# A change to a kernel

A Trainium2 kernel in Tile for eight cores. Each change is traced through the code before it is run; then its result is given, and at the end why.

## The inputs

From the reference program:

~~~python
D_MODEL = 1024
BATCH = 1
SEQ = 512
DEPTH = 1
GDN_HEADS = 8
GDN_HEAD_DIM = 128
GDN_WIDTH = GDN_HEADS * GDN_HEAD_DIM
CONV_WIDTH = 4
GDN_CHUNK = 64
FOX_HEADS = 16
FOX_HEAD_DIM = 64
FOX_WIDTH = FOX_HEADS * FOX_HEAD_DIM
FOX_BLOCK = 128
D_FF = -(-8 * D_MODEL // (3 * 256)) * 256
EPS = 1e-6
IN_SPLITS = (
    GDN_WIDTH, GDN_WIDTH, GDN_WIDTH,
    GDN_WIDTH,
    GDN_HEADS, GDN_HEADS,
    FOX_WIDTH, FOX_WIDTH, FOX_WIDTH,
    FOX_HEADS,
    FOX_WIDTH,
    D_MODEL, D_MODEL,
)
D_IN = sum(IN_SPLITS)
kernel_name = "hybrid_gdn_fox_gated_merge"
_drawn_inputs = setup_float32
def setup_float32(seed: int = 0) -> dict:
    key = jax.random.key(0)
    ks = jax.random.split(key, 20)
    f32 = jnp.float32
    def dense(k, fan_in, fan_out):
        return jax.random.normal(k, (DEPTH, fan_in, fan_out), f32) * fan_in ** -0.5
    def gain(k, n):
        return 1.0 + 0.02 * jax.random.normal(k, (DEPTH, n), f32)
    x = jax.random.normal(ks[0], (BATCH, SEQ, D_MODEL), f32)
    dt = jnp.exp(jax.random.uniform(ks[5], (DEPTH, GDN_HEADS), f32,
                                    minval=np.log(1e-3), maxval=np.log(1e-1)))
    return {
        "x": x,
        "norm_mix_w": gain(ks[1], D_MODEL),
        "w_in": dense(ks[2], D_MODEL, D_IN),
        "conv_w": jax.random.normal(ks[3], (DEPTH, CONV_WIDTH, 3 * GDN_WIDTH), f32) * CONV_WIDTH ** -0.5,
        "a_log": jnp.log(jax.random.uniform(ks[4], (DEPTH, GDN_HEADS), f32, minval=1.0, maxval=16.0)),
        "dt_bias": dt + jnp.log(-jnp.expm1(-dt)),
        "gdn_norm_w": gain(ks[6], GDN_HEAD_DIM),
        "fox_f_bias": jax.random.uniform(ks[7], (DEPTH, FOX_HEADS), f32, minval=1.0, maxval=4.0),
        "w_branch_a": dense(ks[8], GDN_WIDTH, D_MODEL),
        "w_branch_b": dense(ks[9], FOX_WIDTH, D_MODEL),
        "w_out": dense(ks[10], D_MODEL, D_MODEL),
        "norm_ffn_w": gain(ks[11], D_MODEL),
        "w_gate": dense(ks[12], D_MODEL, D_FF),
        "w_up": dense(ks[13], D_MODEL, D_FF),
        "w_down": dense(ks[14], D_FF, D_MODEL),
        "norm_final_w": 1.0 + 0.02 * jax.random.normal(ks[15], (D_MODEL,), f32),
    }
def setup_float32(seed=0):
    import zlib
    import numpy as np
    out = dict(_drawn_inputs(seed))
    spreads = {}
    factors = {'norm_mix_w': 4.354, 'gdn_norm_w': 8.0, 'norm_ffn_w': 13.378, 'norm_final_w': 8.189}
    for name, (base, spread) in spreads.items():
        noise = np.random.default_rng([zlib.crc32(name.encode()), seed]).standard_normal(out[name].shape)
        drawn = base * np.exp(spread * noise) if base else spread * noise
        out[name] = __import__('jax').numpy.asarray(drawn.astype(out[name].dtype))
    for name, factor in factors.items():
        out[name] = (out[name] * factor).astype(out[name].dtype)
    return out
def setup_inputs():
    return {k: jnp.asarray(v).astype(jnp.bfloat16) for k, v in setup_float32(0).items()}
~~~

## The kernel

This version passes the check below. Parts that the changes do not touch are left out, as marked.

~~~python
import numpy as np
import ml_dtypes
from concourse import mybir, bass
AF = mybir.ActivationFunctionType
OP = mybir.AluOpType
BF = mybir.dt.bfloat16
F32 = mybir.dt.float32
AX = ("core_a", "core_b", "hbm")
GRP = [list(range(8))]
def input_shard_spec():
    return {
        "w_gate": (None, None, AX),
        "w_up": (None, None, AX),
        "w_down": (None, AX, None),
        "a_log": (None, AX),
        "dt_bias": (None, AX),
        "fox_f_bias": (None, AX),
    }
def _consts():
    i = np.arange(128)
    ident = np.eye(128)
    triu = (i[:, None] <= i[None, :]).astype(np.float32)
    sl = (i[:, None] > i[None, :]).astype(np.float32)
    cm = np.where(i[None, :] > i[:, None], -1e30, 0.0)
    masks = []
    for b in (1, 2, 4, 8, 16, 32, 64):
        j, c = i[:, None], i[None, :]
        m = (j // (2 * b) == c // (2 * b)) & ((c // b) % 2 == 1) & ((j // b) % 2 == 0)
        masks.append(m.astype(np.float32))
    big = np.stack([triu, sl, cm] + masks, 1).reshape(128, -1)
    return ident.astype(ml_dtypes.bfloat16), big.astype(ml_dtypes.bfloat16)
def kernel(tc, ins, outs):
    nc = tc.nc
    x = ins["x"][0]
    out = outs[0][0]
    w = ins["w_in"][0]
    V, A, PE, G = nc.vector, nc.scalar, nc.tensor, nc.gpsimd
    c_id, c_big = _consts()
    t_id = nc.inline_tensor(c_id, name="c_id")
    t_big = nc.inline_tensor(c_big, name="c_big")
    pid = nc.sync.partition_id()
    def mm(o, l, r, start, stop, tr=False):
        return PE.matmul(o, l, r, start=start, stop=stop, skip_group_check=True, is_transpose=tr or None)
    def act(o, i, f, **k):
        return A.activation(o, i, f, **k)
    def table(name):
        A.preload_act_table_set(name)
    NLE, EXP = "natural_log_exp_and_others", "exp_and_others"
    ET = mybir.EngineType
    with tc.sbuf_pool(name="sb", bufs=1) as sb, tc.psum_pool(name="ps", bufs=1) as ps, \
            tc.manual_schedule(engines={ET.PE, ET.Activation, nc.vector.engine, nc.sync.engine}):
        def T(shape, dt, name, tag=None, bufs=None):
            tag = tag or SHARE.get(name)
            if tag is None:
                return sb.tile(shape, dt, name=name)
            return sb.tile(shape, dt, name=name, tag=tag, bufs=bufs or 1)
        SHARE = {}
        for tag, names in (
                ("xt1", "rb0"), ("xt2", "rb1"),
                ("w_k", "dn00"), ("w_v", "dn01"), ("wo", "dn10"), ("w_z", "dn11"),
                ("w_fq", "rd00"), ("w_fk", "rd01"), ("wa", "rd10"), ("w_fo", "rd11"),
                ("cb0", "junk1 HT00"), ("cb1", "junk3 HT01"), ("kq", "junk0"), ("uw", "junk2"),
                ("L3", "fw10"), ("L4", "fw11"), ("L5", "rso0"), ("L6", "rso1"), ("xt3", "HT11"), ("th_k", "thz"), ("th_v", "tho"), ("egb", "sq_q"),
                ("L0", "gu01"), ("L1", "gu10"), ("L2", "gu12"),
                ("diag", "eg"), ("pad_k", "pkb"), ("pad_v", "eb"), ("pad_q", "ea"), ("PT", "fall0"), ("wb", "fall1"), ("xt0", "HT10")):
            for n in [tag] + names.split():
                SHARE[n] = tag
        _n = [0]
        def _nm(a):
            _n[0] += 1
            return f"{a}{_n[0]}"
        def P(tag, shape, dt=F32):
            _n[0] += 1
            return ps.tile(shape, dt, name=f"{tag}{_n[0]}", tag=tag, bufs={"tu": 2, "w": 1, "y": 2, "x": 3}[tag])
        zero = T([128, 512], BF, "zero")
        V.memset(zero[:], 0.0)
        eps = T([128, 2], F32, "eps")
        V.memset(eps[:, 0:1], 1e-6)
        V.memset(eps[:, 1:2], 5.12e-10)
        ones = T([128, 128], BF, "ones")
        V.memset(ones[:], 1.0)
        ones1k = T([128, 128], BF, "ones1k")
        V.memset(ones1k[:], 1.0 / 1024)
        ones128 = T([128, 128], BF, "ones128")
        V.memset(ones128[:], 1.0 / 128)
        half4 = T([128, 4], F32, "half4")
        V.memset(half4[:], -0.5)
        sgn = T([128, 4, 4], F32, "sgn")
        V.memset(sgn[:], -1.0)
        V.memset(sgn[:, :, 0:1], 1.0)
        coef = T([128, 4], F32, "coef")
        V.memset(coef[:], -1.0)
        cwr = T([128, 128], BF, "cwr")
        nfr = T([128, 128], BF, "nfr")
        nrow = T([128, 128], BF, "nrow")
        bias4 = T([128, 4], BF, "bias4")
        V.memset(bias4[:], 0.0)
        warm = P("w", [128, 512])
        def keep_warm(n):
            for _ in range(n):
                mm(warm[:], zero[:, 0:128], zero[:], True, True)
        table(NLE)
        xt = [T([128, 1024], BF, f"xt{i}") for i in range(4)]
        ident = T([128, 128], BF, "ident")
        big = T([128, 10, 128], BF, "big")
        alog = T([128, 1], BF, "alog")
        w4 = T([128, 8, 4], BF, "w4")
        apid = nc.scalar.partition_id()
        nc.scalar.dma_start(out=nrow[0:8, :], in_=ins["norm_mix_w"][0].rearrange("(k p) -> k p", p=128))
        for c in (1, 2, 0):
            nc.scalar.dma_start(out=cwr[4 * c:4 * c + 4, :], in_=ins["conv_w"][0][:, bass.ds(apid * 128 + 1024 * c, 128)])
        nc.gpsimd.dma_start(out=bias4[:, 0:1], in_=ins["dt_bias"][0:1, 0:1].partition_broadcast(128))
        nc.gpsimd.dma_start(out=bias4[:, 2:4], in_=ins["fox_f_bias"][0:1, 0:2].partition_broadcast(128))
        nc.gpsimd.dma_start(out=alog[:], in_=ins["a_log"][0:1, 0:1].partition_broadcast(128))
        nc.gpsimd.dma_start(out=nfr[0:8, :], in_=ins["norm_ffn_w"][0].rearrange("(k p) -> k p", p=128))
        nc.gpsimd.dma_start(out=nfr[8:16, :], in_=ins["norm_final_w"].rearrange("(k p) -> k p", p=128))
        nc.gpsimd.dma_start(out=nfr[16:17, :], in_=ins["gdn_norm_w"][0:1, :])
        for i in range(2):
            nc.sync.dma_start(out=xt[i][:], in_=x[i * 128:(i + 1) * 128, :])
        nc.sync.dma_start(out=ident[:], in_=t_id[:, :])
        for i in range(2, 4):
            nc.sync.dma_start(out=xt[i][:], in_=x[i * 128:(i + 1) * 128, :])
        ws = {}
        def load_w(name, off):
            t = T([128, 8, 128], BF, "w_" + name)
            nc.sync.dma_start(out=t[:], in_=w[:, bass.ds(pid * 128 + off, 128)].rearrange("(k p) c -> p k c", p=128))
            ws[name] = t
        load_w("k", 1024)
        load_w("fk", 5136)
        nc.sync.dma_start(out=w4[:, :, 0:1], in_=w[:, bass.ds(pid + 4096, 1)].rearrange("(k p) c -> p k c", p=128))
        nc.sync.dma_start(out=w4[:, :, 1:2], in_=w[:, bass.ds(pid + 4104, 1)].rearrange("(k p) c -> p k c", p=128))
        nc.sync.dma_start(out=w4[:, :, 2:4], in_=w[:, bass.ds(pid * 2 + 7184, 2)].rearrange("(k p) c -> p k c", p=128))
        nc.sync.dma_start(out=big[:].rearrange("p a b -> p (a b)"), in_=t_big[:, :])
        load_w("v", 2048)
        load_w("q", 0)
        load_w("fq", 4112)
        load_w("z", 3072)
        load_w("fv", 6160)
        load_w("fo", 7200)
        xm = T([128, 1024], BF, "xm")
        V.memset(xm[64:128, :], 0.0)
        wa = T([128, 8, 1024], BF, "wa")
        wb = T([128, 8, 1024], BF, "wb")
        wo = T([128, 8, 1024], BF, "wo")
        wg = T([128, 8, 384], BF, "wg")
        wu = T([128, 8, 384], BF, "wu")
        wd = T([128, 3, 1024], BF, "wd")
        V.memset(wg[:, :, 352:384], 0.0)
        V.memset(wu[:, :, 352:384], 0.0)
        V.memset(wd[96:128, 2, :], 0.0)
        TRIU, SL, CM = big[:, 0, :], big[:, 1, :], big[:, 2, :]
        MASK = [big[:, 3 + i, :] for i in range(7)]
        keep_warm(9)
        xn = [T([128, 2, 8, 128], BF, f"xn{i}") for i in range(2)]
        xnT = [xn[i // 2][:, i % 2, :, :] for i in range(4)]
        ssx = T([128, 4], F32, "ssx")
        lnx = T([128, 4], F32, "lnx")
        ssv = T([128, 2], F32, "ssv")
        rsx = T([128, 4], F32, "rsx")
        cols = T([128, 40], F32, "cols")
        nmw, cwc, nfw, nlw, gnw = cols[:, 0:8], cols[:, 8:20], cols[:, 20:28], cols[:, 28:36], cols[:, 36:37]
        pcl = P("tu", [128, 40])
        mm(pcl[:, 0:8], nrow[0:8, :], ident[0:8, 0:8], True, True)
        def flat(t):
            return t[:].rearrange("p a b -> p (a b)")
        def bcol(c, k, n=128):
            return c.unsqueeze(2).to_broadcast([128, k, n])
        pkh = [P("y", [128, 2, 128]) for _ in range(2)]
        def k_tile(i):
            for k in range(8):
                mm(pkh[i // 2][:, i % 2, :], ws["k"][:, k, :], xnT[i][:, k, :], i % 2 == 0 and k == 0, k == 7)
        dgs = []
        def x_scale(i):
            junk = T([128, 1024], BF, f"junk{i}")
            if i < 2:
                act(junk[:, 0:512], xt[i][:, 0:512], AF.Square, accum_out=ssx[:, i:i + 1])
                V.tensor_tensor_reduce(junk[:, 512:1024], xt[i][:, 512:1024], xt[i][:, 512:1024], 1.0 / 1024, 1e-6, OP.mult, OP.add, accum_out=ssv[:, i:i + 1])
            else:
                act(junk[:], xt[i][:], AF.Square, accum_out=ssx[:, i:i + 1])
            act(lnx[:, i:i + 1], ssx[:, i:i + 1], AF.Ln, scale=1.0 / 1024, bias=ssv[:, i:i + 1] if i < 2 else eps[:, 0:1])
            act(rsx[:, i:i + 1], lnx[:, i:i + 1], AF.Exp, scale=-0.5)
        def x_diag(i):
            dg = T([128, 128], BF, f"dg{i}", "dg", 2)
            V.tensor_scalar(dg[:], ident[:], rsx[:, i:i + 1], None, OP.mult)
            dgs.append(dg)
        def x_tr(i):
            pts = [P("x" if i % 2 == 0 else "tu", [128, 4, 128]) for _ in range(2)]
            for hh in range(2):
                for k in range(4):
                    mm(pts[hh][:, k, :], xt[i][:, (4 * hh + k) * 128:(4 * hh + k + 1) * 128], dgs[i][:], k == 0, True)
            return pts
        def x_ev(i, pts, hh, on_act):
            if on_act:
                for k in range(4):
                    act(xnT[i][:, 4 * hh + k, :], pts[hh][:, k, :], AF.Copy, scale=nmw[:, 4 * hh + k:4 * hh + k + 1])
            else:
                V.tensor_tensor(xnT[i][:, 4 * hh:4 * hh + 4, :], pts[hh][:], bcol(nmw[:, 4 * hh:4 * hh + 4], 4), OP.mult)
        pads = {}
        for name in ("k", "v", "q"):
            pads[name] = T([128, 3 + 512], BF, "pad_" + name)
            V.memset(pads[name][:, 0:3], 0.0)
        gt = T([128, 4, 4], F32, "gt")
        beta = T([128, 4], F32, "beta")
        gtri = T([128, 4, 128], BF, "gtri")
        ghl = T([128, 2, 4, 4], BF, "ghl")
        def g_tile(i):
            for k in range(8):
                mm(pg[:, i, :], xnT[i][:, k, :], w4[:, k, :], i == 0 and k == 0, k == 7)
# ... lines 209 to 255 left out
        VV = [T([128, 4, 128], BF, f"V{h}") for h in range(2)]
# ... lines 257 to 265 left out
        def proj_chunks(name, p, swap=False):
            for i in range(4):
                for k in range(8):
                    l, r = (xnT[i][:, k, :], ws[name][:, k, :]) if swap else (ws[name][:, k, :], xnT[i][:, k, :])
                    mm(p[:, i, :], l, r, i == 0 and k == 0, k == 7)
                if i < 3:
                    yield 0.55
# ... lines 273 to 300 left out
        def load_gu(t, nm):
            for h in range(2):
                nc.sync.dma_start(out=t[:, 4 * h:4 * h + 4, 0:352], in_=ins[nm][0][512 * h:512 * h + 512, :].rearrange("(k p) c -> p k c", p=128))
        def gdn():
# ... lines 305 to 314 left out
            def kconv(h):
                pc = P("tu", [128, 2, 128])
                for j in range(4):
                    mm(flat(pc), diag[:, 4 + j, :], pad[:, 256 * h + j:256 * h + j + 256], j == 0, j == 3)
                pcs.append(pc)
# ... lines 320 to 350 left out
            for h in range(2):
                nc.sync.dma_start(out=xm[32 * h:32 * h + 32, :], in_=x[bass.ds(pid * 32 + 256 * h, 32), :])
            for t, nm in ((wb, "w_branch_b"), (wa, "w_branch_a"), (wo, "w_out")):
                for k in range(8):
# ... lines 355 to 368 left out
            L = [None] + [T([128, 4, 128], BF, f"L{lv}") for lv in range(1, 7)]
# ... lines 370 to 383 left out
            TU = [P("tu", [128, 4, 128]) for _ in range(2)]
# ... lines 385 to 390 left out
            for lv in range(1, 7):
                last = lv == 6
                Ys = [None, None]
                def ystage(g):
                    cur = TUs[g][(lv - 1) % 2]
                    pY = P("y", [128, 2, 128])
                    for c in range(2):
                        mm(pY[:, c, :], L[lv][:, 2 * g + c, :], cur[:, c, :], c == 0, True)
                    Y = T([128, 2, 128], BF, f"Y{lv}_{g}", f"Y{g}", 2)
                    (V.tensor_copy if g == 0 else A.copy)(Y[:], pY[:])
                    Ys[g] = Y
                def tstage(g):
                    cur, nxt, Y = TUs[g][(lv - 1) % 2], TUs[g][lv % 2], Ys[g]
                    for c in range(2):
                        if not last:
                            mm(TU[g][:, c, :], cur[:, 2 + c, :], Y[:, c, :], False, True)
                        mm(TU[g][:, 2 + c, :], Y[:, c, :], cur[:, 2 + c, :], False, True)
                    o = 2 if last else 0
                    (A.copy if g == 0 else V.tensor_copy)(nxt[:, o:4, :], TU[g][:, o:4, :])
# ... lines 410 to 414 left out
        FILL = 0.8
# ... lines 416 to 425 left out
        live = {}
        done = set()
        def proj(name, swap=False):
            def g():
                p = live[name] = P("x", [128, 4, 128])
                yield from proj_chunks(name, p, swap)
                yield 0.55
            return g
        def pad_ev(name):
            return lambda: A.copy(pads[name][:, 3:], flat(live[name]))
        def conv(s, name):
            def g():
                pc = live["c" + name] = P("x", [128, 512])
                for j in range(4):
                    mm(pc[:], diag[:, s * 4 + j, :], pads[name][:, j:j + 512], j == 0, j == 3)
                yield 1.05
            return g
        def conv_ev(name):
            th = T([128, 512], BF, "th_" + name)
            def s1():
                act(th[:], live["c" + name][:], AF.Tanh, scale=0.5)
            def s2():
                o = c2[name] = T([128, 4, 128], BF, "c2_" + name)
                V.scalar_tensor_tensor(flat(o), th[:], 1.0, live["c" + name][:], OP.add, OP.mult)
            return s1, s2
        def trans(nm):
            def g():
                p = live["t" + nm] = P("w", [128, 4, 128], BF)
                for n in range(4):
                    mm(p[:, n, :], c2[nm][:, n, :], ident[:], True, True, tr=True)
                yield 0.27
            return g
        def pk_ev():
            V.scalar_tensor_tensor(hrinv[:], sk[:], 0.5, rk[:], OP.mult, OP.mult)
            V.tensor_tensor(br[:], beta[:], rk[:], OP.mult)
            V.tensor_tensor(esr[:], ecol[:, 1, :], rk[:], OP.mult)
            G.tensor_tensor(dTm[:], dT[:], TRIU.unsqueeze(1).to_broadcast([128, 4, 128]), OP.mult)
            V.tensor_tensor(vk[:, :, 1, :], live["tk"][:], bcol(ecol[:, 0, :], 4), OP.mult)
        def pk_ev2():
            V.tensor_tensor(kq[:, :, 0, :], live["tk"][:], bcol(esr[:], 4), OP.mult)
        def pv_ev():
            V.tensor_tensor(vk[:, :, 0, :], live["tv"][:], bcol(hrinv[:], 4), OP.mult)
            done.add("v")
        def pe():
            p = live["e"] = P("w", [128, 4, 128])
            mm(p[:], ones[:], gtri[:], True, True)
            yield 0.27
        def pe_ev():
            act(egb[:], live["e"][:], AF.Exp)
            G.tensor_tensor(qe[:], c2["q"][:], egb[:], OP.mult)
            G.tensor_tensor(sq_q[:], flat(c2["q"]), flat(c2["q"]), OP.mult)
            done.add("e")
        def pqk():
            p = live["qk"] = P("w", [128, 4, 128])
            for n in range(4):
                mm(p[:, n, :], c2["k"][:, n, :], c2["q"][:, n, :], n == 0, True)
            yield 0.27
        def pqk_ev(ns):
            def f():
                for n in ns:
                    V.scalar_tensor_tensor(kq[:, n, 1, :], live["qk"][:, n, :], rk[:, n:n + 1], dTm[:, n, :], OP.mult, OP.mult)
                if 3 in ns:
                    done.add("qk")
            return f
        fkT = T([128, 512], BF, "fkT")
        def fk_ev():
            A.copy(fkT[:], flat(live["fk"]))
        def fq_ev():
            p = live["fq"]
            act(fq[0][0:64, :], flat(p)[0:64], AF.Copy, scale=0.125)
            act(fq[1][64:128, :], flat(p)[64:128], AF.Copy, scale=0.125)
        def fv_ev():
            p = live["fv"]
            for h in range(2):
                A.copy(VV[h][:, :, 64 * h:64 * h + 64], p[:, :, 64 * h:64 * h + 64])
        def z_ev():
            live["thz"] = T([128, 512], BF, "thz")
            act(live["thz"][:], flat(live["z"]), AF.Tanh, scale=0.5)
        def z_ev2():
            V.scalar_tensor_tensor(zz[:], live["thz"][:], 1.0, flat(live["z"]), OP.add, OP.mult)
            done.add("z")
        def fo_ev():
            tho = live["tho"] = T([128, 512], BF, "tho")
            act(tho[:], flat(live["fo"]), AF.Tanh, scale=0.5)
        pkb = T([128, 8, 64], BF, "pkb")
        pkm = T([128, 8, 2, 64], BF, "pkm")
        pka = T([128, 8, 64], BF, "pka")
        def m_ev(i, name):
            def f():
                act(pkm[:, :, i, :].rearrange("p s (h f) -> p h s f", h=2), flat(live[name]).rearrange("p (h s f) -> p h s f", h=2, s=8), AF.Tanh, scale=0.5)
            return f
        def pipe(items):
            pend = []
            def step():
                for e in list(pend):
                    e.pop(0)()
                    if not e:
                        pend.remove(e)
            def run(it):
                g, *evs = it
                inner = evs.pop() if isinstance(evs[-1], dict) else {}
                for i, c in enumerate(g()):
                    step()
                    yield c
                    if i in inner:
                        yield from run(inner[i])
                pend.append(evs)
            for it in items:
                yield from run(it)
                if it is items[-1]:
                    while pend:
# ... lines 537 to 540 left out
        PT = T([128, 2, 4, 512], BF, "PT")
        pms = {}
        def fS(n):
            W = 128 * (n + 1)
            def g():
                if W <= 256:
                    st = P("x", [128, 2, 256])
                for h in range(2):
                    s = st[:, h, :] if W <= 256 else P("x", [128, 512])[:]
                    live["s", h] = s
                    mm(s[:, 0:W], fq[h][:, n * 128:n * 128 + 128], fkT[:, 0:W], h == 0 or W > 256, False)
                    mm(s[:, n * 128:W], ident[:], CM, False, True)
                yield 0.3 + 0.135 * n
            sos = {}
            def s1():
                for h in range(2):
                    s = live["s", h]
                    so = sos[h] = T([128, 512], F32, f"so{h}{n}", "so", 2)
                    V.tensor_tensor_reduce(so[:, 0:W], s[:, 0:W], cb[h][:, 0:W], -1.0, 1e30, OP.add, OP.min, accum_out=nmx[:, h, n:n + 1])
            def s2():
                for h in range(2):
                    Pm = pms[h, n] = T([128, 512], BF, f"P{h}{n}", "Pm", 4)
                    act(Pm[:, 0:W], sos[h][:, 0:W], AF.Exp, scale=-1.0, bias=nmx[:, h, n:n + 1], accum_out=sm[:, h, n:n + 1])
            def s3():
                for h in range(2):
                    V.reciprocal(rsm[:, h, n:n + 1], sm[:, h, n:n + 1])
                    V.tensor_scalar(pms[h, n][:, 0:W], pms[h, n][:, 0:W], rsm[:, h, n:n + 1], 0.5, OP.mult, OP.mult)
                done.add(("P", n))
            return (g, s1, s2, s3) if n < 1 else (g, s1, s2, lambda: None, s3)
        def fP(n):
            W = 128 * (n + 1)
            def g():
                assert ("P", n) in done
                pp = live["pp", n] = P("w", [128, 2, 4, 128], BF)
                for h in range(2):
                    for m in range(n + 1):
                        mm(pp[:, h, m, :], pms[h, n][:, m * 128:m * 128 + 128], ident[:], True, True, tr=True)
                yield 0.14 * (n + 1)
            def ev():
                A.copy(PT[:, :, 0:n + 1, n * 128:n * 128 + 128], live["pp", n][:, :, 0:n + 1, :])
            return g, ev
        def fV(half):
            q0 = 256 * half
            def g():
                pob = live["pob", half] = P("x", [128, 256])
                todo = [(h, m) for m in range(2 * half + 2) for h in range(2)]
                for i, (h, m) in enumerate(todo):
                    if half and i in (3, 6):
                        yield 0.3
# ... lines 590 to 593 left out
                if half:
                    bcast(live["cc"], 0, eb[:], pkb[:], "a2a")
                yield 0.4 + 0.4 * half
            return g
# ... lines 598 to 600 left out
        S = [None] + [T([128, 128], BF, f"S{i}") for i in (1, 2, 3)]
        oa = [pka[:, :, 32 * h:32 * h + 32] for h in range(2)]
        def gdn_uw(half):
            yield from gate("v")
            n0 = 2 * half
            for c in range(2):
# ... lines 607 to 615 left out
        def gate(*names):
            while not all(n in done for n in names):
                yield 0.5
        tails = {}
        def gdn_tail_a():
            yield from gate("e", "qk", "z")
            pS = P("tu", [128, 3, 128])
            pac = P("tu", [128, 2, 2, 128])
# ... lines 624 to 641 left out
            def out(h):
                lo = 256 * h
                act(sq_o[h][:], flat(poa[h]), AF.Square)
                V.scalar_tensor_tensor(og[h][:], flat(poa[h]), hgw[:], zz[:, lo:lo + 256], OP.mult, OP.mult)
                tails[h] = sq_o[h], og[h]
# ... lines 647 to 657 left out
            def ln(half):
                prs = P("x", [128, 256])
                mm(prs[:], cqq[:], sq_q[:, 256 * half:256 * half + 256], True, False)
                mm(prs[:], ones128[:], tails[half][0][:], False, True)
                act(rso[half][:], prs[:], AF.Ln, bias=eps[:, 1:2])
            def fin(half):
                act(rsb[half][:], rso[half][:], AF.Exp, scale=-0.5)
                V.tensor_tensor(oa[half], tails[half][1][:].rearrange("p (s f) -> p s f", s=8), rsb[half][:].rearrange("p (s f) -> p s f", s=8), OP.mult)
# ... lines 666 to 670 left out
        def drain(*gens):
            gens = list(gens)
            while gens:
                for g in list(gens):
                    try:
                        next(g)
                    except StopIteration:
                        gens.remove(g)
        def seq(*gens):
            for g in gens:
                yield from g
        def par(*gens):
            gens = list(gens)
            while gens:
                for g in list(gens):
                    try:
                        yield next(g)
                    except StopIteration:
                        gens.remove(g)
        def weave(main, fill):
            t = 0.0
            for dt_ in main:
                t += dt_
                while t > 0:
                    c = next(fill, None)
                    if c is None:
                        t = 0.0
                        break
                    t -= c
        eb = T([128, 8, 64], BF, "eb")
        em = T([128, 8, 2, 64], BF, "em")
        ea = T([128, 8, 64], BF, "ea")
        HT = [[T([128, 8, 128], BF, f"HT{h}{b}") for b in range(2)] for h in range(2)]
        rb = [T([128, 8, 32], F32, f"rb{h}") for h in range(2)]
        h1 = [T([128, 8, 32], BF, f"h1{h}") for h in range(2)]
        def bcast(cc, i, dst, src, kind):
            kw = {"rearrange": "R p S f -> S p R f"} if kind == "a2a" else {"repeat": "R p f -> S p R f"}
            inc = cc.remote_dma_broadcast_einops(dst, src, remote_sem=cc.sems[i], **kw)
            cc.wait_inc(cc.sems[i], inc, acquire=[dst])
        def ymm(p, W_, r, start):
            for mt in range(8):
                for k in range(8):
                    mm(p[:, mt, :], W_[:, k, mt * 128:mt * 128 + 128], r(k), start and mt == 0 and k == 0, k == 7)
                if mt % 2:
                    yield 0.4
        yt = {}
        def ystart(cc):
            yt["b"] = pyb = P("x", [128, 8, 64])
            yield from ymm(pyb, wb, lambda k: eb[:, k, :], True)
        def yphase(cc):
            pyb = yt["b"]
            p0 = [P("y", [128, 4, 32]) for _ in range(2)]
            p1 = P("w", [128, 8, 32])
            php = [lambda mt: p0[mt // 4][:, mt % 4, :], lambda mt: p1[:, mt, :]]
            for h in range(2):
                for mt in range(8):
                    mm(php[h](mt), xm[:, mt * 128:mt * 128 + 128], id2[:, 32 * h:32 * h + 32], mt == 0 or h == 0 and mt == 4, False)
            yb2 = T([128, 8, 64], BF, "yb2")
            V.scalar_tensor_tensor(yb2[:], em[:, :, 1, :], 1.0, pyb[:], OP.add, OP.mult)
            pya = [P("tu", [128, 4, 64]) for _ in range(2)]
            ya2 = T([128, 8, 64], BF, "ya2")
            y2 = T([128, 8, 64], BF, "y2")
            for b in range(2):
                for m in range(4):
                    for k in range(8):
                        mm(pya[b][:, m, :], wa[:, k, (4 * b + m) * 128:(4 * b + m + 1) * 128], ea[:, k, :], m == 0 and k == 0, k == 7)
                kb = slice(4 * b, 4 * b + 4)
                V.scalar_tensor_tensor(ya2[:, kb, :], em[:, kb, 0, :], 1.0, pya[b][:], OP.add, OP.mult)
                V.tensor_tensor(y2[:, kb, :], ya2[:, kb, :], yb2[:, kb, :], OP.add)
                yield 1.1
            h1w = [T([128, 8, 32], BF, f"h1w{h}") for h in range(2)]
            sqh = [T([128, 8, 32], BF, f"sqh{h}") for h in range(2)]
            rh = [T([128, 32], F32, f"rh{h}") for h in range(2)]
            def stats(h):
                prh = P("x", [128, 32])
                for mt in range(8):
                    mm(prh[:], ones1k[:], sqh[h][:, mt, :], mt == 0, mt == 7)
                act(rh[h][:], prh[:], AF.Ln, bias=eps[:, 0:1])
                act(rh[h][:], rh[h][:], AF.Exp, scale=-0.5)
                bcast(cc, 5 + 3 * h, rb[h][:], rh[h][:], "ag")
            def wo_mm(h, b, mts):
                for mt in mts:
                    for k in range(4 * b, 4 * b + 4):
                        mm(php[h](mt), wo[:, k, mt * 128:mt * 128 + 128], y2[:, k, 32 * h:32 * h + 32], False, k == 7)
            wo_mm(0, 0, range(8))
            for g in range(2):
                ks = slice(4 * g, 4 * g + 4)
                wo_mm(0, 1, range(4 * g, 4 * g + 4))
                V.tensor_tensor(h1w[0][:, ks, :], p0[g][:], bcol(hnfw[:, ks], 4, 32), OP.mult)
                bcast(cc, 3 + g, HT[0][g][:], h1w[0][:, ks, :].rearrange("p k t -> p (k t)"), "ag")
                act(sqh[0][:, ks, :], p0[g][:], AF.Square, scale=0.5)
                act(h1[0][:, ks, :], p0[g][:], AF.Copy, scale=0.5)
            wo_mm(1, 0, range(8))
            stats(0)
            wo_mm(1, 1, range(8))
            V.tensor_tensor(h1w[1][:], p1[:], bcol(hnfw[:], 8, 32), OP.mult)
            for g in range(2):
                bcast(cc, 6 + g, HT[1][g][:], h1w[1][:, 4 * g:4 * g + 4, :].rearrange("p k t -> p (k t)"), "ag")
            act(sqh[1][:], p1[:], AF.Square, scale=0.5)
            act(h1[1][:], p1[:], AF.Copy, scale=0.5)
            yield 0.1
            stats(1)
        def keep_warm_y(n):
            wt = P("x", [128, 512])
            for _ in range(n):
                mm(wt[:], zero[:, 0:128], zero[:], True, True)
        aT = {}
        def ffn_f(half, f):
            pg = P("y", [128, 256])
            pu = P("tu", [128, 256])
            rbf = flat(rb[half])
            for p, W_ in ((pg, wg), (pu, wu)):
                for k in range(8):
                    mm(p[:], W_[:, k, f * 128:f * 128 + 128], HT[half][k // 4][:, :, (k % 4) * 32:(k % 4) * 32 + 32], k == 0, k == 7)
                    if k == 3:
                        yield 0.5
                if p is pg:
                    yield 0.02
                    g = T([128, 256], BF, f"g{half}{f}", "gg", 2)
                    tg = T([128, 256], BF, f"tg{half}{f}", "tg", 2)
                    gr = T([128, 256], BF, f"gr{half}{f}", "gr", 2)
                    V.tensor_tensor(g[:], pg[:], rbf, OP.mult)
                    act(tg[:], g[:], AF.Tanh, scale=0.5)
                    g2 = T([128, 256], BF, f"g2{half}{f}", "g2", 2)
                    V.tensor_tensor(g2[:], g[:], rbf, OP.mult)
                    V.scalar_tensor_tensor(gr[:], tg[:], 1.0, g2[:], OP.add, OP.mult)
                    yield 0.5
            af = T([128, 256], BF, f"a{half}{f}")
            V.tensor_tensor(af[:], pu[:], gr[:], OP.mult)
            aT[half, f] = af
            yield 0.5
        TP = ((0, 20), (20, 12))
        rd = [[T([128, 8, 128 if h == 0 else 8 * TP[j][1]], BF, f"rd{h}{j}") for j in range(2)] for h in range(2)]
        fall0_ = T([128, 8, 256], BF, "fall0")
        fall1_ = T([128, 2, 8, 256], BF, "fall1")
        fall = [fall0_[:], [fall1_[0:4 * TP[i][1], i, :, :] for i in range(2)]]
        def down1(cc, s0):
            for tp, (t0, n) in enumerate(TP):
                dn = T([128, 8, 8, n], BF, f"dn1{tp}")
                nb = 4 - 2 * tp
                w = 8 // nb
                p = [P("x" if b < 3 else "y", [128, w, 8 * n]) for b in range(nb)]
                def part(b, fs):
                    for f in fs:
                        r = aT[1, f][:].rearrange("p (s t) -> p s t", s=8)[:, :, t0:t0 + n]
                        for m in range(w):
                            mt = w * b + m
                            mm(p[b][:, m, :], wd[:, f, mt * 128:mt * 128 + 128], r, f == 0 and m == 0, f == 2)
                def evac(b):
                    o = dn[:, :, w * b:w * b + w, :].rearrange("p s m t -> p m s t")
                    i = p[b][:].rearrange("p m (s t) -> p m s t", s=8)
                    if b % 2 == 0:
                        V.tensor_scalar(o, i, 0.5, None, OP.mult)
                    else:
                        act(o, i, AF.Copy, scale=0.5)
                for b in range(nb):
                    part(b, (0, 1))
                yield 1.0
                for b in range(nb):
                    part(b, (2,))
                    evac(b)
                bcast(cc, s0 + tp, rd[1][tp][:], dn[:].rearrange("p s m t -> p s (m t)"), "a2a")
                yield 0.6
        def down(half, cc, s0):
            for j in range(2):
                dn = T([128, 8, 4, 32], BF, f"dn{half}{j}")
                for qq in range(2):
                    p = P("x", [128, 2, 256])
                    for f in range(3):
                        for c in range(2):
                            mt = 2 * (2 * qq + c) + j
                            mm(p[:, c, :], wd[:, f, mt * 128:mt * 128 + 128], aT[half, f][:], f == 0 and c == 0, f == 2)
                    o = dn[:, :, 2 * qq:2 * qq + 2, :].rearrange("p s q t -> p q s t")
                    i = p[:].rearrange("p q (s t) -> p q s t", s=8)
                    if qq == 0:
                        V.tensor_scalar(o, i, 0.5, None, OP.mult)
                    else:
                        act(o, i, AF.Copy, scale=0.5)
                    yield 0.8
                bcast(cc, s0 + j, rd[half][j][:], dn[:].rearrange("p s q t -> p s (q t)"), "a2a")
        nlb = nlw.rearrange("p (q j) -> p j q", j=2)
        def col_rms(sq, n, tag, rf):
            prf = P(tag, [4 * n, n])
            for i, a in enumerate(sq):
                mm(prf[:], ones1k[:, 0:4 * n], a, i == 0, i == len(sq) - 1)
            pick = T([4 * n, n], F32, _nm("pick"))
            V.tensor_tensor_reduce(pick[:], prf[:], emask[0:4 * n, 0:n], 1.0, 0.0, OP.mult, OP.add, accum_out=rf[:])
            act(rf[:], rf[:], AF.Ln, bias=eps[0:4 * n, 0:1])
            act(rf[:], rf[:], AF.Exp, scale=-0.5)
        def final0(cc, s0):
            a4 = T([128, 4, 128], F32, "a4")
            rs = T([128, 4, 32], F32, "rs0")
            sqf = T([128, 2, 4, 32], BF, "sqf0")
            fw1 = T([128, 2, 32, 4], BF, "fw10")
            h1j = h1[0][:].rearrange("p (q j) f -> p j q f", j=2)
            G.tensor_tensor(a4[:], rd[0][0][:, 0:4, :], rd[0][0][:, 4:8, :], OP.add)
            G.tensor_tensor(a4[:, 0:2, :], a4[:, 0:2, :], a4[:, 2:4, :], OP.add)
            G.tensor_tensor(rs[:].rearrange("p q t -> p (q t)"), a4[:, 0, :], a4[:, 1, :], OP.add)
            G.tensor_tensor(rs[:], rs[:], h1j[:, 0, :, :], OP.add)
            G.tensor_tensor(fw1[:, 0, :, :].rearrange("p t q -> p q t"), rs[:], bcol(nlb[:, 0, :], 4, 32), OP.mult)
            yield 1.0
            fn = P("w", [128, 4, 32])
            mm(fn[:], ident[:], h1j[:, 1, :, :], True, False)
            for R in range(8):
                mm(fn[:], ident[:], rd[0][1][:, R, :], False, R == 7)
            yield 0.5
            act(sqf[:, 0, :, :], rs[:], AF.Square)
            act(sqf[:, 1, :, :], fn[:], AF.Square)
            V.tensor_tensor(fw1[:, 1, :, :].rearrange("p t q -> p q t"), fn[:], bcol(nlb[:, 1, :], 4, 32), OP.mult)
            yield 1.0
            rf = T([128, 1], F32, "rf0")
            col_rms([sqf[:, j, q, :] for j in range(2) for q in range(4)], 32, "w", rf)
            pf = P("y", [128, 2, 128], BF)
            for j in range(2):
                mm(pf[:, j, :], fw1[:, j, :, :].rearrange("p t q -> p (t q)"), ident[:], True, True, tr=True)
            yield 0.5
            fo_ = T([128, 256], BF, "fo_0")
            V.tensor_scalar(fo_[:], pf[:].rearrange("p j f -> p (j f)"), rf[:], None, OP.mult)
            for b in range(2):
                bcast(cc, s0 + b, fall[0][64 * b:64 * b + 64], fo_[64 * b:64 * b + 64, :], "ag")
                yield 0.1
        def final1(cc, s0):
            sc = {}
            def red(tp):
                t0, n = TP[tp]
                fn = P(("w", "y")[tp], [128, 8, n])
                mm(fn[:], ident[:], h1[1][:, :, t0:t0 + n], True, False)
                for R in range(8):
                    mm(fn[:], ident[:], rd[1][tp][:, R, :], False, R == 7)
                sqf = T([128, 8, n], BF, f"sqf1{tp}")
                act(sqf[:], fn[:], AF.Square)
                fw1 = T([128, 2, n, 4], BF, f"fw11{tp}")
                V.tensor_tensor(fw1[:].rearrange("p j t q -> p q j t"), fn[:].rearrange("p (q j) t -> p q j t", j=2),
                                nlw.rearrange("p (q j) -> p q j", j=2).unsqueeze(3).to_broadcast([128, 4, 2, n]), OP.mult)
                sc[tp] = sqf, fw1
            def norm(tp):
                n = TP[tp][1]
                sqf, fw1 = sc[tp]
                rf = T([4 * n, 1], F32, f"rf1{tp}")
                col_rms([sqf[:, mt, :] for mt in range(8)], n, "tu", rf)
                pf = P("x", [4 * n, 2, 128], BF)
                for j in range(2):
                    mm(pf[:, j, :], fw1[:, j, :, :].rearrange("p t q -> p (t q)"), ident[:], True, True, tr=True)
                yield
                fo_ = T([4 * n, 256], BF, f"fo_1{tp}")
                V.tensor_scalar(fo_[:], pf[:].rearrange("p j f -> p (j f)"), rf[:], None, OP.mult)
                bcast(cc, s0 + tp, fall[1][tp], fo_[:], "ag")
            red(0)
            red(1)
            drain(norm(0), norm(1))
            o0 = out[0:256, :].rearrange("(r u t) (q f) -> u (t q) r f", u=2, t=16, q=4)
            o1 = out[256:512, :].rearrange("(r t) (q f) -> (t q) r f", t=32, q=4)
            for b in range(2):
                nc.sync.dma_start(out=o0[b], in_=fall[0][64 * b:64 * b + 64])
            for b in range(2):
                nc.sync.dma_start(out=o1[4 * TP[b][0]:4 * sum(TP[b])], in_=fall[1][b])
        fill = pipe([(proj("fk"), fk_ev), (proj("v"), pad_ev("v")), (trans("k"), pk_ev, pk_ev2), (proj("q"), pad_ev("q")), (conv(2, "v"), *conv_ev("v")),
                     (proj("fq"), fq_ev), (conv(0, "q"), *conv_ev("q")), fS(0), (proj("z"), z_ev, z_ev2), (trans("v"), pv_ev), fS(1),
                     (proj("fo"), fo_ev, {1: fP(0), 3: (pqk, pqk_ev((0, 1)), pqk_ev((2, 3)))}), fS(2),
                     (proj("ma"), m_ev(0, "ma"), {1: fP(1)}), fS(3),
                     (proj("fv", True), fv_ev, {0: fP(2), 3: (pe, pe_ev)}), (proj("mb"), m_ev(1, "mb"), {2: fP(3)})])
        weave(gdn(), fill)
        drain(fill)
        fl2 = lambda t: t[:].rearrange("p a b c -> p a (b c)")
        with tc.collective(replica_groups=GRP, sems=9, shared_outs=[eb[:], fl2(em), ea[:]] + [t[:] for t in HT[0] + HT[1] + rb]) as cc:
            live["cc"] = cc
            bcast(cc, 1, fl2(em), fl2(pkm), "a2a")
            ys = ystart(cc)
            ta, tb = gdn_tail_a(), gdn_tail_b()
            drain(gdn_uw(0))
            drain(gdn_uw(1))
            drain(fV(0)())
            next(ta)
            fv = fV(1)()
            next(fv)
            next(ta)
            next(fv)
            next(ta)
            drain(fv)
            drain(ta)
            next(tb)
            drain(tb)
            drain(ys)
            bcast(cc, 2, ea[:], pka[:], "a2a")
            scw = T([1, 2], BF, "scw")
            nc.sync.dma_start(out=scw[:, 0:1], in_=ea[0:1, 7, 0:1])
            load_gu(wu, "w_up")
            yp = yphase(cc)
            for t in yp:
                if t == 0.1:
                    break
            nc.sync.dma_start(out=scw[:].bitcast(F32), in_=rb[0][0:1, 7, 0:1])
            for f in range(3):
                n = 128 if f < 2 else 96
                nc.sync.dma_start(out=wd[0:n, f, :], in_=ins["w_down"][0][f * 128:f * 128 + n, :])
            f00 = ffn_f(0, 0)
            next(f00)
            next(f00)
            drain(yp)
        table(EXP)
        with tc.collective(replica_groups=GRP, sems=8,
                           shared_outs=[t[:] for t in rd[0] + rd[1]] + [fall[0]] + fall[1]) as cc:
            drain(seq(f00, ffn_f(0, 1), ffn_f(0, 2)))
            f10 = ffn_f(1, 0)
            next(f10)
            next(f10)
            weave(down(0, cc, 0), f10)
            fl = final0(cc, 4)
            next(fl)
            drain(seq(f10, ffn_f(1, 1)))
            f12 = ffn_f(1, 2)
            next(f12)
            next(fl)
            next(f12)
            next(f12)
            next(fl)
            drain(f12)
            table(NLE)
            d1 = down1(cc, 2)
            next(d1)
            next(d1)
            next(fl)
            drain(d1)
            drain(fl)
            final1(cc, 6)
~~~

## The check

Each version is built for the chip and then run in the instruction-level simulator with its race detector on. The run must end, and the outputs must be finite and agree with the reference within bounds. A version can fail by a data race, a semaphore race, a deadlock, NaN or inf, wrong values, a read of memory that it has not written, or a refusal by the build. The simulator fills memory that was never written with NaN and refuses most reads of bytes that still belong to an earlier tile. Tile gives a tile its slot at its first write; tiles of one tag take their slots in the order in which the code first writes them, while other ready work may be reordered; a deadlock over slots is found when the kernel is built.

## Change 1, to the kernel above

~~~diff
--- before.py
+++ after.py
@@ -1,6 +1,8 @@
 import numpy as np
 import ml_dtypes
 from concourse import mybir, bass
+from concourse.libnrt import PhysicalAddress
+from concourse.replica_groups import get_dma_mask_from_physical, logical_to_physical_core_id
 AF = mybir.ActivationFunctionType
 OP = mybir.AluOpType
 BF = mybir.dt.bfloat16
@@ -886,9 +888,8 @@
             yield 0.5
             fo_ = T([128, 256], BF, "fo_0")
             V.tensor_scalar(fo_[:], pf[:].rearrange("p j f -> p (j f)"), rf[:], None, OP.mult)
-            for b in range(2):
-                bcast(cc, s0 + b, fall[0][64 * b:64 * b + 64], fo_[64 * b:64 * b + 64, :], "ag")
-                yield 0.1
+            live["fo", 0] = fo_
+            yield 0.1
         def final1(cc, s0):
             sc = {}
             def red(tp):
@@ -914,10 +915,21 @@
                 yield
                 fo_ = T([4 * n, 256], BF, f"fo_1{tp}")
                 V.tensor_scalar(fo_[:], pf[:].rearrange("p j f -> p (j f)"), rf[:], None, OP.mult)
-                bcast(cc, s0 + tp, fall[1][tp], fo_[:], "ag")
+                live["fo", 1, tp] = fo_
             red(0)
             red(1)
             drain(norm(0), norm(1))
+            sends = [(fall[0], live["fo", 0][:]), (fall[1][0], live["fo", 1, 0][:]), (fall[1][1], live["fo", 1, 1][:])]
+            for arm in tc.SwitchCoreId([nc.gpsimd.engine], n=128):
+                r = arm.logical % 8
+                phys = [logical_to_physical_core_id(arm.logical - r + i, arm.node_id_4) for i in range(8)]
+                masks = [get_dma_mask_from_physical(p, phys[0]) for p in phys]
+                dst = PhysicalAddress.from_phys(phys[0], node_id=arm.node_id_4)
+                for i, (to, fr) in enumerate(sends):
+                    cc.remote_dma(to[:, r, :], fr, remote_sem=cc.sems[s0 + i], pid=dst.pnc, routing_id=dst.rid, dma_engine_mask=masks[r])
+                if r == 0:
+                    for i, (to, fr) in enumerate(sends):
+                        cc.wait_inc(cc.sems[s0 + i], sum(bin(m).count("1") for m in masks), acquire=[to])
             o0 = out[0:256, :].rearrange("(r u t) (q f) -> u (t q) r f", u=2, t=16, q=4)
             o1 = out[256:512, :].rearrange("(r t) (q f) -> (t q) r f", t=32, q=4)
             for b in range(2):
@@ -968,7 +980,7 @@
             next(f00)
             drain(yp)
         table(EXP)
-        with tc.collective(replica_groups=GRP, sems=8,
+        with tc.collective(replica_groups=GRP, sems=7,
                            shared_outs=[t[:] for t in rd[0] + rd[1]] + [fall[0]] + fall[1]) as cc:
             drain(seq(f00, ffn_f(0, 1), ffn_f(0, 2)))
             f10 = ffn_f(1, 0)
@@ -992,4 +1004,4 @@
             next(fl)
             drain(d1)
             drain(fl)
-            final1(cc, 6)
+            final1(cc, 4)
~~~

### Trace

1. The diff, hunk by hunk.
- Imports: `PhysicalAddress`, `get_dma_mask_from_physical` and `logical_to_physical_core_id` are added.
- `final0`: the two `bcast(cc, s0 + b, fall[0][64 * b:64 * b + 64], ...)` calls and their two yields go. `live["fo", 0] = fo_` and one yield remain.
- `final1.norm`: `bcast(cc, s0 + tp, fall[1][tp], fo_[:], "ag")` becomes `live["fo", 1, tp] = fo_`.
- `final1`: a list `sends` of three pairs, a `tc.SwitchCoreId` on the GpSimd queue, `cc.remote_dma` into `to[:, r, :]`, and `cc.wait_inc` under `if r == 0`. The output DMAs after it are unchanged.
- The second collective: `sems=8` becomes `sems=7`.
- The call `final1(cc, 6)` becomes `final1(cc, 4)`.

2. Semaphore indices. Do any two users share one? `down(0, cc, 0)` uses 0 and 1, and `down1(cc, 2)` uses 2 and 3. `final0(cc, 4)` now uses none. `final1(cc, 4)` uses `cc.sems[s0 + i]` for i = 0, 1, 2, which is 4, 5 and 6. Seven semaphores hold indices 0 to 6. No index is shared, and none is out of range.

3. Generator steps of `final0`. It formerly yielded 1.0, 0.5, 1.0, 0.5, 0.1, 0.1; it now yields 1.0, 0.5, 1.0, 0.5, 0.1. The main program calls `next(fl)` four times and then `drain(fl)`. The fourth call stops at the yield after the transposes. `drain(fl)` then runs `V.tensor_scalar(fo_[:], ...)` and stores the key. `final1` comes after `drain(fl)`, so `live["fo", 0]` exists. The keys are the tuples `("fo", 0)`, `("fo", 1, 0)` and `("fo", 1, 1)`, while the earlier projection uses the string `"fo"`, so nothing is overwritten. `drain(norm(0), norm(1))` runs both generators past their bare `yield`, so the other two keys are set before `sends` is formed.

4. Shapes. `fall[0]` is [128, 8, 256]; `to[:, r, :]` is [128, 256], which matches `fo_0`. `fall[1][0]` is `fall1_[0:80, 0, :, :]`, so its slice is [80, 256], against `fo_10` of [80, 256]. `fall[1][1]` is `fall1_[0:48, 1, :, :]`, against [48, 256]. For r = 0, 3 and 7 the column blocks are 0:256, 768:1024 and 1792:2048 elements of a partition. The eight senders fill the tile with no overlap. This is the layout that the output rearrangement with index `r` expects.

5. Do the `fo_` tiles live until the sends read them? `fo_0`, `fo_10` and `fo_11` have no entry in `SHARE`, so each has its own storage. The sends read them after the Vector writes, a dependence that Tile tracks on those tiles. GpSimd issues the sends; the operands are SBUF, and no PSUM is touched. This is legal for a DMA.

6. Counting on core 0. Each sender uses `dma_engine_mask=masks[r]`, and the receiver expects `sum(bin(m).count("1") for m in masks)`. With eight senders, each sends once per semaphore, so each semaphore takes the sum over r of the number of mask bits, if one mask bit gives one increment. The Trainium skill's DMA page says that every participating engine posts a +1 and that only the full count means that all data landed. The wait is for the full sum, with one semaphore per destination, so a smaller set of completions cannot meet it. The exact increment of `remote_dma` is not printed; nothing shown contradicts this count.

7. Destination of the sends. `phys[0]` comes from `arm.logical - r + 0`, the first core of the group of eight. Logical 0 gives r = 0 and base 0; logical 3 gives r = 3 and base 0; logical 7 gives r = 7 and base 0. All eight cores send to the one core `phys[0]`. `dst.pnc` and `dst.rid` are derived from it in every arm. No arm sends to any other core.

8. What do cores 1 to 7 hold in `fall`? The removed calls were "ag" broadcasts, with `repeat="R p f -> S p R f"`, so every core S received every block R, and every core executed `cc.wait_inc(cc.sems[i], inc, acquire=[dst])`. After the change, a core with r = 3 receives nothing. Its own block goes to core 0 also; there is no local copy into its own `fall`. It waits on nothing, since `if r == 0` guards both the waits and the acquires.

9. Do those cores read `fall`? The lines after the switch are outside the loop over arms and unguarded: `nc.sync.dma_start(out=o0[b], in_=fall[0][64 * b:64 * b + 64])` and `nc.sync.dma_start(out=o1[...], in_=fall[1][b])`. They run on the sync queue of every core, while the switch names only `nc.gpsimd.engine`. For b = 0 a core with r = 3 reads partitions 0:64 of `fall0`, and for b = 1 partitions 64:128. Then it reads 0:80 and 0:48 of the two halves of `fall1`. No printed line writes a byte of these on that core.

10. What was in those bytes? `SHARE` pairs `("PT", "fall0")` and `("wb", "fall1")`. `PT` was written by `fP(n).ev` and `wb` was loaded from `w_branch_b`. On core 3 the slot therefore holds the old softmax transposes and old weights, under another tile's name. The claim declares a remote destination and moves no data. A read there is of another tile's data. Were the read let through, the output of that core would hold attention probabilities and weights in place of the result.

11. Could the reads be harmless because only core 0's output counts? The kernel prints an `input_shard_spec` and nothing that limits the output to one core. Even then the load itself on cores 1 to 7 is a read of bytes that nobody wrote under that name, which the check lists as a failure on its own. If the simulator's check covers only core 0, or takes a shared output as written, the version would run to correct values on core 0. The printed lines do not settle this.

12. On core 0 itself, does the output DMA come after the arrivals? The waits acquire each `to`, which covers `fall[0]`, `fall[1][0]` and `fall[1][1]`, and the later sync reads depend on those tiles. The order is carried by the acquire of `cc.wait_inc(..., acquire=[to])`.

13. Weighing. Core 0's gather is consistent in shapes, indices and counts. The strongest fault is certain on every schedule: seven cores store from `fall` with no writer, over the leftovers of `PT` and `wb`. The likely first report is a refused read at the output DMAs on a core other than 0; wrong or NaN outputs there come behind it. The remaining route to a pass is that only core 0's output is examined and the other cores' reads are tolerated.

Verdict before the run: it reads memory that it has not written, or goes out of bounds (chance of passing: 30 in 100).

### Result

The version read memory that it had not written, or went out of bounds.

~~~text
concourse.bass_interp.WorkerFailure: Worker process crashed during simulation: 3 (exit code 1), 4 (exit code 1), 6 (exit code 1), 7 (exit code 1), 8 (exit code 1)
Worker 3 raised RuntimeError: Attempt to read data for sbuf tensor fall0_411 (id: 126) accessed memory that's potentially conflicting with
- PT_385 (line 58, id: 100)
(The other workers' errors are in this exception's `raised`, and on stderr.)
~~~

## Trying a fix

Step 9 found this, and step 10 the old owner. In the message, Worker 3 reads `fall0_411` (id: 126), whose bytes conflict with `PT_385` (id: 100), the pair in `SHARE`. Only the arms with `r == 0` receive data, so the four output DMAs belong under that guard, after the waits.

~~~diff
--- before.py
+++ after.py
@@ -931,10 +931,10 @@
                     for i, (to, fr) in enumerate(sends):
                         cc.wait_inc(cc.sems[s0 + i], sum(bin(m).count("1") for m in masks), acquire=[to])
-            o0 = out[0:256, :].rearrange("(r u t) (q f) -> u (t q) r f", u=2, t=16, q=4)
-            o1 = out[256:512, :].rearrange("(r t) (q f) -> (t q) r f", t=32, q=4)
-            for b in range(2):
-                nc.sync.dma_start(out=o0[b], in_=fall[0][64 * b:64 * b + 64])
-            for b in range(2):
-                nc.sync.dma_start(out=o1[4 * TP[b][0]:4 * sum(TP[b])], in_=fall[1][b])
+                    o0 = out[0:256, :].rearrange("(r u t) (q f) -> u (t q) r f", u=2, t=16, q=4)
+                    o1 = out[256:512, :].rearrange("(r t) (q f) -> (t q) r f", t=32, q=4)
+                    for b in range(2):
+                        nc.gpsimd.dma_start(out=o0[b], in_=fall[0][64 * b:64 * b + 64])
+                    for b in range(2):
+                        nc.gpsimd.dma_start(out=o1[4 * TP[b][0]:4 * sum(TP[b])], in_=fall[1][b])
         fill = pipe([(proj("fk"), fk_ev), (proj("v"), pad_ev("v")), (trans("k"), pk_ev, pk_ev2), (proj("q"), pad_ev("q")), (conv(2, "v"), *conv_ev("v")),
                      (proj("fq"), fq_ev), (conv(0, "q"), *conv_ev("q")), fS(0), (proj("z"), z_ev, z_ev2), (trans("v"), pv_ev), fS(1),
~~~

Cores with r from 1 to 7 no longer read `fall`, and core 0 reads it only after the counts that its arm acquires. The DMAs move to the GpSimd queue because the switch names only that engine. Two risks remain: the check may want an output from every core, and the sum of mask bits may differ from what `remote_dma` adds. The first is the heavier, since nothing printed limits the output to one core. Chance of passing: 66 in 100.

The patched version passed the check.

The run confirms the guard: with the four output DMAs only in the arms with `r == 0`, nothing on the other cores reads `fall`. The patch cures the fault and keeps the gather. It gives up the stores from seven cores and the sync queue for these DMAs. Both `fall` tiles are covered. The pass suggests that seven cores' outputs are not compared; it does not state it. The patched version was not run on a chip.

## Why change 1 failed

The rule that decides the case comes from the check: most reads of bytes that still belong to an earlier tile are refused, the output DMAs' reads of `fall` among them. Before the change, the "ag" `bcast` calls filled `fall` on every core, and each core's output DMAs waited for the count through `acquire=[dst]`. The slots therefore had a writer wherever they were read. On a chip (not run), the unguarded DMAs would store old bytes as output on seven cores.

The trace in hindsight. The forecast was right. Steps 8 to 10 decided it.

Step 8 has two false phrases. "every core executed `cc.wait_inc`": it only declares a coming count and by default executes nothing. "It waits on nothing": a dependent after the join waits for the largest count over the arms, and the join pads the other arms up to it. So in the failing version the seven cores' output DMAs do wait, but a padded count brings no bytes. In the patched version the DMAs stand inside the arm and wait for that arm's count.

Step 6's increment of one per mask bit is a guess, marked as such; the passing run is consistent with it. Step 11's doubt is settled in part: the reads of several workers are checked, and `shared_outs` did not count as a write. Since the patched version passes with no store from seven cores, likely only the first core's output is compared.

To carry over. When an all-gather becomes a gather to one core, check every unguarded later read of the destination on the other cores: a wait or its padding writes nothing, and a shared slot still holds the earlier tile.
